# A change to a kernel

A Trainium2 kernel in Tile. Each change is traced through the code before it is run; then its result is given, and at the end why.

## The inputs

From the reference program:

~~~python
D_MODEL = 1024
BATCH = 1
SEQ = 512
DEPTH = 1
GRID_W = 64
CTX_LEN = 256
EPS = 1e-6
GLA_HEADS = 4
GLA_DK = D_MODEL // 2 // GLA_HEADS
GLA_DV = D_MODEL // GLA_HEADS
GLA_QK = GLA_HEADS * GLA_DK
GLA_V = GLA_HEADS * GLA_DV
GLA_RANK = 16
GLA_TAU = 16.0
GLA_CHUNK = 64
SSM_INNER = 2 * D_MODEL
SSM_HEADDIM = 64
SSM_HEADS = SSM_INNER // SSM_HEADDIM
SSM_GROUPS = 4
SSM_HPG = SSM_HEADS // SSM_GROUPS
SSM_STATE = 128
SSM_BC = SSM_GROUPS * SSM_STATE
SSM_CONV = 4
CONV_LEFT = 2
SSM_CONV_DIM = SSM_INNER + 2 * SSM_BC
SSM_CHUNK = 128
D_FF = ((8 * D_MODEL // 3 + 255) // 256) * 256
IN_WIDTHS = (GLA_QK, GLA_QK, GLA_V, GLA_V, GLA_RANK, GLA_RANK,
             SSM_INNER, SSM_INNER, SSM_BC, SSM_BC, SSM_HEADS, SSM_HEADS,
             D_MODEL, D_MODEL)
D_IN = sum(IN_WIDTHS)
kernel_name = "hybrid_gla_ssd_prefix_dit"
_first_inputs = setup_inputs
_narrow_inputs = setup_inputs
~~~

The reference program's inputs, by name, type and shape:

~~~text
x: float32 [1, 512, 1024]
c: float32 [1, 1024]
ctx: float32 [1, 256, 1024]
c_ctx: float32 [1024]
w_ada: float32 [1, 1024, 6144]
b_ada: float32 [1, 6144]
norm1_w: float32 [1, 1024]
w_in: float32 [1, 1024, 10336]
gla_up_f: float32 [1, 16, 512]
gla_bias_f: float32 [1, 512]
gla_up_b: float32 [1, 16, 512]
gla_bias_b: float32 [1, 512]
gla_norm_w: float32 [1, 256]
conv_w: float32 [1, 4, 3072]
conv_b: float32 [1, 3072]
dt_bias_f: float32 [1, 32]
dt_bias_b: float32 [1, 32]
a_log_f: float32 [1, 32]
a_log_b: float32 [1, 32]
d_skip: float32 [1, 32]
ssm_norm_w: float32 [1, 2048]
w_pa: float32 [1, 1024, 1024]
w_pb: float32 [1, 2048, 1024]
w_out: float32 [1, 1024, 1024]
norm2_w: float32 [1, 1024]
w_gate: float32 [1, 1024, 2816]
w_up: float32 [1, 1024, 2816]
w_down: float32 [1, 2816, 1024]
final_norm_w: float32 [1024]
~~~

## The kernel

This version passes the check below. Parts that the changes do not touch are left out, as marked.

~~~python
from contextlib import ExitStack, nullcontext
import concourse.bass as bass
import concourse.tile as tile
from concourse import mybir
from concourse._compat import with_exitstack
F32 = mybir.dt.float32
F32R = mybir.dt.float32r
I32 = mybir.dt.int32
U8 = mybir.dt.uint8
AF = mybir.ActivationFunctionType
ALU = mybir.AluOpType
P = 128
D = 1024
KD = D // P
SEQ = 512
CTX = 256
NT = SEQ + CTX
NCH = SEQ // P
D_FF = 2816
NFF = D_FF // P
HEADS = 4
DK = 128
DV = 256
GROUPS = 4
HPG = 8
EPS = 1e-6
TAU = 16.0
GRID = 64
C_Q, C_K, C_V, C_R, C_LRF, C_LRB = 0, 512, 1024, 2048, 3072, 3088
C_Z, C_XS, C_BM, C_CM, C_DTF, C_DTB = 3104, 5152, 7200, 7712, 8224, 8256
C_GA, C_GB = 8288, 9312
V_CS, V_BADA, V_N1, V_N2, V_CW, V_CB = 0, 16, 64, 72, 80, 176
V_TOT = 200
R_GN, R_DS, R_DTB, R_AL, R_SN, R_FN, R_N2 = 0, 256, 288, 352, 416, 2464, 3488
R_TOT = 4512
M_ID, M_LE, M_GE, M_GT, M_LT, M_ONE = range(6)
M_TOT = 6
LEVELS = (1, 2, 4, 8, 16, 32, 64)
def weight_plan():
    plan = []
    def blk(key, src, r0, nk, c0, nc):
        plan.append((key, src, r0, nk, c0, nc))
# ... lines 43 to 47 left out
    def some_late(n):
        for _ in range(n):
            if late:
                j = late.pop(0)
                blk(("ada", j), "w_ada", 0, 8, j * P, P)
    def gla(h):
        blk(("q", h), "w_in", 0, 8, C_Q + h * DK, P)
        blk(("k", h), "w_in", 0, 8, C_K + h * DK, P)
        for kh in range(2):
            blk(("v", h, kh), "w_in", kh * 512, 4, C_V + h * DV, DV)
        for kh in range(2):
            blk(("r", h, kh), "w_in", kh * 512, 4, C_R + h * DV, DV)
    def ssd(g):
        blk(("bm", g), "w_in", 0, 8, C_BM + g * P, P)
        blk(("cm", g), "w_in", 0, 8, C_CM + g * P, P)
        for j in range(4):
            blk(("xs", g, j), "w_in", 0, 8, C_XS + g * 512 + j * P, P)
        for c in range(2):
            for kh in range(2):
                blk(("z", g, c, kh), "w_in", kh * 512, 4, C_Z + g * 512 + c * 256, 256)
    def pa(pr):
        for c in range(4):
            blk(("pa", pr, c), "w_pa", pr * 512, 4, c * 256, 256)
    def pb(g):
        for c in range(4):
            blk(("pb", g, c), "w_pb", g * 512, 4, c * 256, 256)
# ... lines 74 to 101 left out
PLAN = weight_plan()
WIDX = {b[0]: i for i, b in enumerate(PLAN)}
WSHAPE = {b[0]: (b[3], b[5]) for b in PLAN}
@with_exitstack
def hybrid_layer_kernel(ctx: ExitStack, tc: tile.TileContext, x, xc, wts, vec, rows, up, msk, lvl, out):
    nc = tc.nc
    PSUM = bass.MemoryType.PSUM
    DRAM = bass.MemoryType.DRAM
    top = ctx.enter_context(tc.tile_pool(name="top", bufs=1, side="right"))
    top.tile([P, 120], F32, name="top_pad")
    cst = ctx.enter_context(tc.tile_pool(name="cst", bufs=1))
    cst.tile([P, 104], F32, name="low_pad")
    wp = ctx.enter_context(tc.tile_pool(name="wp", bufs=2))
    sml = ctx.enter_context(tc.tile_pool(name="sml", bufs=2))
    ps = ctx.enter_context(tc.tile_pool(name="ps", bufs=4, space=PSUM))
    dr = ctx.enter_context(tc.tile_pool(name="dr", bufs=1, space=DRAM))
    def mm_bank(name):
        return ps.tile([P, 512], F32, tag="mm", name=name)
    def sm_bank(name):
        return ps.tile([P, 512], F32, tag="sm", name=name)
    vecs = cst.tile([P, V_TOT], F32, name="vecs")
    nc.scalar.dma_start(vecs, vec)
    mkr = cst.tile([P, 5, P], F32R, name="mkr")
    idt = cst.tile([P, P], F32, name="idt")
    le8 = cst.tile([P, P], U8, name="le8")
    one = cst.tile([P, 1], F32, name="one")
    nc.vector.memset(one, 1.0)
    rsm = cst.tile([P, R_DTB], F32, name="rsm")
    nc.gpsimd.dma_start(rsm, rows[0:1, 0:R_DTB].to_broadcast([P, R_DTB]))
    ident = idt[:, :]
    negh = cst.tile([P, 4], F32, name="negh")
    nc.vector.memset(negh, -0.5)
    def rstd_of(ss, n, name):
        w = ss.shape[1]
        v = sml.tile([P, w], F32, tag="rv", name=f"rv_{name}", bufs=4)
        nc.vector.tensor_scalar(v, ss, 1.0 / n, EPS, ALU.mult, ALU.add)
        r = sml.tile([P, w], F32, tag="rr", name=f"rr_{name}", bufs=4)
        nc.gpsimd.tensor_tensor(r, v, negh[:, 0:w], ALU.pow)
        return r
    def load_raw(key):
        nk, ncol = WSHAPE[key]
        t = wp.tile([P, nk, ncol], F32, tag="raw", name="raw_" + "_".join(map(str, key)), bufs=3)
        nc.sync.dma_start(t, wts[WIDX[key]].rearrange("p (k c) -> p k c", k=nk))
        return t
    split_pool = [False]
    in_start = [False]
    def split_w(key, hi, lo, row=None):
        with nullcontext() if in_start[0] else tc.high_priority():
            raw = load_raw(key)
            if row is not None:
                nc.gpsimd.tensor_tensor(raw[:, 0, :], raw[:, 0, :], row, ALU.mult)
            nc.scalar.activation(hi, raw, AF.Copy)
            (nc.gpsimd if split_pool[0] else nc.vector).tensor_tensor(lo, raw, hi.bitcast(F32), ALU.subtract)
        return hi, lo
    ahead = {}
    def load_w(key, row=None):
        if key in ahead:
            return ahead.pop(key)
        nk, ncol = WSHAPE[key]
        nm = "_".join(map(str, key))
        hi = wp.tile([P, nk, ncol], F32R, tag="whi", name="whi_" + nm)
        lo = wp.tile([P, nk, ncol], F32R, tag="wlo", name="wlo_" + nm)
        return split_w(key, hi, lo, row)
    def mm3(out_, aH, aL, bH, bL, start, stop):
        nc.tensor.matmul(out_, aH, bH, start=start, stop=False)
        nc.tensor.matmul(out_, aH, bL, start=False, stop=False)
        nc.tensor.matmul(out_, aL, bH, start=False, stop=stop)
    cs = cst.tile([P, KD, 2], F32, name="cs")
    ada = cst.tile([P, 48, 2], F32, name="ada")
    nc.vector.memset(ada, 0.0)
    def ada_bias(j, pt, w):
        nc.vector.tensor_tensor(ada[:, j, 0:w], pt[:, 0:w], vecs[:, V_BADA + j:V_BADA + j + 1].to_broadcast([P, w]), ALU.add)
    mix = ExitStack()
    hp = ExitStack()
    hpool = hp.enter_context(tc.tile_pool(name="hp", bufs=1, side="right"))
    hH = hpool.tile([P, KD, NT], F32R, name="hH")
    hL = hpool.tile([P, KD, NT], F32R, name="hL")
    s1 = cst.tile([P, KD, 2], F32, name="s1")
    with tc.tile_pool(name="st", bufs=1) as st:
        tcs = st.tile([P, KD, 2], F32, name="tcs")
# ... lines 182 to 184 left out
        nc.vector.scalar_tensor_tensor(cs, tcs, 1.0, craw, ALU.add, ALU.mult)
        nc.vector.tensor_scalar(cs, cs, 0.5, None, ALU.mult)
        csw = st.tile([P, KD, 32], F32, name="csw")
        nc.gpsimd.memset(csw, 0.0)
        nc.gpsimd.tensor_copy(csw[:, :, 0:2], cs)
        xs_ = [st.tile([P, D], F32, name=f"xt_{i}") for i in range(6)]
        xnT = st.tile([P, KD, NT], F32, name="xnT")
        mk = st.tile([P, M_TOT, P], F32, name="mk")
        def load_aw(b):
            ts = []
            for i in range(2):
                n = WIDX[("ada0", b, 2 * i)]
                raw = st.tile([P, 4, 512], F32, tag="aw", name=f"aw_{b}_{i}", bufs=6)
                nc.sync.dma_start(raw.rearrange("p (j k) c -> p j (k c)", j=2), wts[n:n + 2].rearrange("j p c -> p j c"))
                ts.append(raw)
            return ts
        def load_x(i):
            nc.sync.dma_start(xs_[i], x[i * P:(i + 1) * P, :] if i < 4 else xc[(i - 4) * P:(i - 3) * P, :])
        aw = [None] * 4
        nc.sync.dma_start(mk, msk)
        nc.vector.tensor_copy(idt, mk[:, M_ID, :])
        nc.gpsimd.tensor_copy(mkr, mk[:, 1:6, :])
        nc.gpsimd.tensor_copy(le8, mk[:, M_LE, :])
        sel = st.tile([P, 2], F32, name="sel")
# ... lines 209 to 219 left out
        def ada_first(b):
# ... lines 221 to 224 left out
            with tc.high_priority():
                ar = st.tile([P, 512], F32, tag="ar", name=f"ar_{b}", bufs=2)
# ... lines 227 to 232 left out
                for c in range(2):
                    j0 = 8 * c + k0
                    nc.vector.tensor_tensor(ada[:, j0:j0 + 2, :], pv[:, c],
                                            vecs[:, V_BADA + j0:V_BADA + j0 + 2].unsqueeze(2).to_broadcast([P, 2, 2]), ALU.add)
                nc.vector.scalar_tensor_tensor(
                    s1[:, k0:k0 + 2, :], ada[:, 8 + k0:10 + k0, :], 1.0,
                    vecs[:, V_N1 + k0:V_N1 + k0 + 2].unsqueeze(2).to_broadcast([P, 2, 2]), ALU.add, ALU.mult)
        def h_of(b):
            for k in (2 * b, 2 * b + 1):
                for w, t0, n in ((0, 0, SEQ), (1, SEQ, CTX)):
                    xv = xnT[:, k, t0:t0 + n]
                    nc.scalar.activation(hH[:, k, t0:t0 + n], xv, AF.Identity, bias=ada[:, k, w:w + 1], scale=s1[:, k, w:w + 1])
                    nc.vector.tensor_scalar(xv, xv, s1[:, k, w:w + 1], ada[:, k, w:w + 1], ALU.mult, ALU.add)
                nc.vector.tensor_tensor(hL[:, k, :], xnT[:, k, :], hH[:, k, :].bitcast(F32), ALU.subtract)
        for i in range(6):
            sq = st.tile([P, D], F32, tag="sq", name=f"xsq_{i}")
            ss = sml.tile([P, 1], F32, tag="ss", name=f"xss_{i}", bufs=4)
            nc.scalar.activation(sq, xs_[i], AF.Square, accum_out=ss)
            r = rstd_of(ss, D, f"x{i}")
            nc.vector.tensor_scalar(xs_[i], xs_[i], r, None, ALU.mult)
            for half in range(2):
                pt = sm_bank(f"xT_{i}_{half}")
# ... lines 255 to 262 left out
    pj = mix.enter_context(tc.tile_pool(name="pj", bufs=2))
    ch = mix.enter_context(tc.tile_pool(name="ch", bufs=1))
# ... lines 265 to 267 left out
    def some_ada():
# ... lines 269 to 276 left out
        if late:
            j = late.pop(0)
            raw = load_raw(("ada", j))
            nc.gpsimd.tensor_tensor(raw, raw, cs[:, :, 0:1].to_broadcast([P, KD, P]), ALU.mult)
            for n in (4, 2):
                nc.gpsimd.tensor_tensor(raw[:, 0:n, :], raw[:, 0:n, :], raw[:, n:2 * n, :], ALU.add)
            pr_ = sml.tile([P, P], F32, tag="apr", name=f"apr_{j}", bufs=1)
            nc.gpsimd.tensor_tensor(pr_, raw[:, 0, :], raw[:, 1, :], ALU.add)
            half_done.append((j, pr_))
    def proj_cols(key, with_ctx):
# ... lines 287 to 293 left out
        lat = mm_bank("l_" + nm)
        cx = mm_bank("c_" + nm) if with_ctx else None
        for k in range(KD):
            st, sp = k == 0, k == KD - 1
# ... lines 298 to 324 left out
    M = pj.tile([P, NT], F32, tag="cva", name="M")
# ... lines 326 to 330 left out
    early_in = ch.tile([P, 8, 512], F32, tag="y16", name="early_in")
    upr = early_in[0:96, 0:2]
    nc.gpsimd.dma_start(upr, up)
    dtr = early_in[:, 2, 0:P]
    nc.gpsimd.dma_start(dtr, rows[0:1, R_DTB:R_DTB + P].to_broadcast([P, P]))
    U = pj.tile([96, 2, 512], F32R, tag="p4", name="U")
    nc.scalar.activation(U, upr, AF.Copy)
    nc.vector.tensor_tensor(U[32:64], upr[32:64], U[32:64].bitcast(F32), ALU.subtract)
    MS = []
    for d in range(2):
        rs = slice(32 * d, 32 * d + 32)
        m_ = pj.tile([96, NT], F32R, tag="cvt", name=f"MS_{d}")
# ... lines 343 to 346 left out
    lvt = cst.tile([P, 7, P], U8, name="lvt")
    lvf = pj.tile([P, 7, P], F32, tag="p4", name="lvf")
    nc.gpsimd.dma_start(lvf, lvl)
    nc.gpsimd.tensor_copy(lvt, lvf)
    gnh = rsm[:, R_GN:R_GN + DV]
    nc.vector.tensor_scalar(gnh, gnh, 0.5, None, ALU.mult)
    def gla_proj_qk(h):
        lat, _ = proj_cols(("q", h), False)
        qT = pj.tile([P, SEQ], F32, tag="p3", name=f"qT_{h}")
        nc.scalar.activation(qT, lat, AF.Copy, scale=float(DK) ** -0.5)
        big = pj.tile([P, 3072], F32, tag="x12", name=f"kv_{h}")
# ... lines 358 to 369 left out
    def gla_proj_vr(h, qT, vt, kt, kT):
# ... lines 371 to 374 left out
        rw = pj.tile([P, 4, DV], F32, tag="p4", name=f"rw_{h}")
        for b in range(2):
# ... lines 377 to 380 left out
            nc.vector.scalar_tensor_tensor(rv, rv, 1.0, pv, ALU.add, ALU.mult)
            nc.gpsimd.tensor_tensor(rv, rv, gnh.unsqueeze(1).to_broadcast([P, 2, DV]), ALU.mult)
        return qT, vt, kt, kT, rw
    def gla_proj(h):
        return gla_proj_vr(h, *gla_proj_qk(h))
    gdr = dr.tile([P, 2, 2, 6, 512], F32, name="gdr")
    for d in range(2):
        for i in range(6):
            pt = sm_bank(f"pre_{d}_{i}")
            nc.tensor.matmul(pt, MS[d][:, i * P:(i + 1) * P], U[:, d, :], start=True, stop=True)
            e = ch.tile([P, 512], F32, tag="s2", name=f"ge_{d}_{i}", bufs=7)
            nc.scalar.activation(e, pt, AF.Abs)
            nc.scalar.activation(e, e, AF.Exp, scale=-1.0)
            nc.scalar.activation(e, e, AF.Ln, bias=1.0)
            nc.vector.scalar_tensor_tensor(e, pt, 0.0, e, ALU.min, ALU.subtract)
            gh = ch.tile([P, 512], F32R, tag="z", name=f"gh_{d}_{i}", bufs=4)
            gl = ch.tile([P, 512], F32R, tag="E4", name=f"gl_{d}_{i}", bufs=4)
# ... lines 398 to 402 left out
    v = ch.tile(dsh, F32, tag="s2", name="dt_v", bufs=7)
    for b, i0, n in ((0, 0, 4), (1, 4, 2)):
# ... lines 405 to 407 left out
        nc.vector.tensor_tensor(
            v[:, i0:i0 + n, :], pt[:, 0:n * P].rearrange("p (i c) -> p i c", c=P)[:, :, 64:128],
            dtr[:, 0:64].unsqueeze(1).to_broadcast([P, n, 64]), ALU.add)
    def dt_tile(name):
        return ch.tile(dsh, F32, tag="s2", name=name, bufs=7)
    e = dt_tile("dt_e")
    nc.scalar.activation(e, v, AF.Abs)
    nc.scalar.activation(e, e, AF.Exp, scale=-1.0)
    u = dt_tile("dt_u")
    nc.vector.tensor_scalar(u, e, 1.0, None, ALU.add)
    lu = dt_tile("dt_lu")
    nc.scalar.activation(lu, u, AF.Ln)
# ... lines 420 to 426 left out
    dtb = cst.tile([P, 4, 32], F32, name="dtb")
    nc.vector.tensor_copy(dtb, dt[:, 0:4, 32:64])
    ldt = dt_tile("dt_ln")
    nc.vector.tensor_scalar(u, dt, 1e-9, None, ALU.max)
    nc.scalar.activation(ldt, u, AF.Ln)
    small = ch.tile(dsh, I32, tag="s2", name="dt_small", bufs=7)
    nc.vector.tensor_scalar(small, v, -17.0, None, ALU.is_lt)
    nc.vector.copy_predicated(ldt, small, v)
    nA = ch.tile([P, 64], F32, tag="s2", name="nA", bufs=7)
    ln_end = nc.scalar.activation(nA, dtr[:, 64:128], AF.Exp)
    a = dt_tile("dt_a")
    nc.vector.scalar_tensor_tensor(a, dt, -1.0, nA.unsqueeze(1).to_broadcast(dsh), ALU.mult, ALU.mult)
    aH = ch.tile(dsh, F32R, tag="s2", name="dt_aH", bufs=7)
    nc.scalar.activation(aH, a, AF.Copy)
    aL = ch.tile(dsh, F32R, tag="s2", name="dt_aL", bufs=7)
    nc.vector.tensor_tensor(aL, a, aH.bitcast(F32), ALU.subtract)
    def mask_mm(o, m, sl, start=True, stop=True):
        for p_, t in enumerate((aH, aL)):
            nc.tensor.matmul(o, mkr[:, m - 1, :], t[sl], start=(start and p_ == 0), stop=(stop and p_ == 1))
    al = slice(None)
    pc = sm_bank("cum")
    mask_mm(pc[:, 0:128], M_LE, (al, slice(0, 4), slice(0, 32)))
    mask_mm(pc[:, 128:256], M_GE, (al, slice(0, 4), slice(32, 64)))
    mask_mm(pc[:, 256:512], M_ONE, (al, slice(0, 4)))
    cum = ch.tile([P, 2, 4, 32], F32, tag="s2", name="cum", bufs=7)
    nc.vector.tensor_copy(cum, pc[:, 0:256].rearrange("p (d i h) -> p d i h", d=2, i=4))
    etot = cst.tile([P, 4, 64], F32, name="etot")
    nc.scalar.activation(etot, pc[:, 256:512].rearrange("p (i h) -> p i h", i=4), AF.Exp)
    pc2 = sm_bank("suf")
    sf = pc2[:, 0:192].rearrange("p (i h) -> p i h", i=6)
# ... lines 457 to 461 left out
    coef = cst.tile([P, 2, 6, 32], F32, name="coef")
    nc.scalar.activation(coef, pc2[:, 0:384].rearrange("p (d i h) -> p d i h", d=2, i=6), AF.Exp)
    for d in range(2):
        nc.vector.tensor_tensor(coef[:, d], coef[:, d], dt[:, :, 32 * d:32 * d + 32], ALU.mult)
    ebias = cst.tile([P, 2, 4, 32], F32, name="ebias")
    for d in range(2):
        nc.vector.tensor_tensor(ebias[:, d], ldt[:, 0:4, 32 * d:32 * d + 32], cum[:, d], ALU.subtract)
    cdr = dr.tile([2, 4, 32, P], F32, name="cdr")
    for d in range(2):
        pt = sm_bank(f"cumT_{d}")
        nc.tensor.transpose(pt[:, 0:P], cum[:, d].rearrange("p i h -> p (i h)"), ident)
        ct = ch.tile([P, P], F32, tag="s2", name=f"cumT_{d}", bufs=7)
        nc.vector.tensor_copy(ct, pt[:, 0:P])
        nc.gpsimd.dma_start(cdr[d].rearrange("i h t -> (i h) t"), ct)
    ecum = cst.tile([P, 2, 4, 32], F32, name="ecum")
    nc.scalar.activation(ecum, cum, AF.Exp)
    pr = gla_proj(0)
    class Early:
        def __getattr__(self, fn):
            def issue(*args, **kwargs):
                with tc.high_priority():
                    return getattr(nc.tensor, fn)(*args, **kwargs)
            return issue
    early = Early()
    def gla_chain(h, qT, vt, kt, kT, rw, oH, oL):
        def s2(name, shape=(P, SEQ)):
            return ch.tile(list(shape), F32, tag="s2", name=f"{name}_{h}", bufs=7)
        cm, kd = [], []
        for d, mc, ms, n0, far, near in ((0, M_LE, M_GT, 0, 4, 5), (1, M_GE, M_LT, 1, 5, 4)):
            tag = ("cva", "cvt")[d]
            gp = []
            for p_ in range(2):
                gd = pj.tile([P, 6, DK], F32R, tag=tag, name=f"g_{h}_{d}_{p_}")
# ... lines 495 to 512 left out
            kk = pj.tile([P, 5, DK], F32, tag=tag, name=f"kd_{h}_{d}")
            nc.scalar.activation(kk[:, 0:3, :], px[:, 0:384].rearrange("p (i c) -> p i c", c=DK), AF.Exp, scale=1.0 / TAU)
            nc.scalar.activation(kk[:, 3:5, :], py[:, 0:256].rearrange("p (i c) -> p i c", c=DK), AF.Exp, scale=1.0 / TAU)
            nc.vector.tensor_tensor(kk[:, 0:3, :], kk[:, 0:3, :], kt[:, n0:n0 + 3, :], ALU.mult)
            nc.vector.tensor_tensor(kk[:, 3:5, :], kk[:, 3:5, :], kt[:, 4:6, :], ALU.mult)
            kd.append(kk)
        qd = []
        tot = sml.tile([P, 2, 4], F32, tag="gtot", name=f"gtot_{h}", bufs=2)
        for d in range(2):
            q_ = s2(f"qd{d}")
            nc.scalar.activation(q_, cm[d], AF.Exp)
            col = P - 1 if d == 0 else 0
            nc.vector.tensor_copy(tot[:, d, :], q_.rearrange("p (n t) -> p n t", t=P)[:, :, col])
            nc.vector.tensor_tensor(q_, q_, qT, ALU.mult)
            qd.append(q_)
        S = [ch.tile([P, 2, DV], F32, tag="z", name=f"S_{h}_{n}", bufs=4) for n in range(NCH)]
        for d, order in ((0, (0, 1, 2, 3)), (1, (3, 2, 1, 0))):
            n0 = 0 if d == 0 else 1
            pt = sm_bank(f"S0_{h}_{d}")
            early.matmul(pt[:, 0:DV], kd[d][:, 3, :], vt[:, 4, :], start=True, stop=False)
            early.matmul(pt[:, 0:DV], kd[d][:, 4, :], vt[:, 5, :], start=False, stop=True)
            nc.scalar.activation(S[order[0]][:, d, :], pt[:, 0:DV], AF.Copy)
            for a_, b_ in zip(order[:-1], order[1:]):
                pt = sm_bank(f"S_{h}_{d}_{b_}")
                early.matmul(pt[:, 0:DV], kd[d][:, a_ - n0, :], vt[:, a_, :], start=True, stop=True)
                nc.vector.scalar_tensor_tensor(S[b_][:, d, :], S[a_][:, d, :], tot[:, d, a_:a_ + 1], pt[:, 0:DV],
                                               ALU.mult, ALU.add)
        att = s2("att", (P, NCH, P))
        pt = sm_bank(f"dg_{h}")
        for n in range(NCH):
            tk = slice(n * P, (n + 1) * P)
            early.matmul(pt[:, tk], kT[:, tk], qT[:, tk], start=True, stop=True)
        nc.vector.scalar_tensor_tensor(att, pt.rearrange("p (n t) -> p n t", t=P), 2.0,
                                       ident.unsqueeze(1).to_broadcast([P, NCH, P]), ALU.mult, ALU.mult)
        for li, c in enumerate(LEVELS):
            nb = SEQ // (2 * c)
            eq = ch.tile([P, SEQ], F32, tag="E4", name=f"eq_{h}_{c}", bufs=4)
            vw = lambda t: t.rearrange("p (b s c) -> p b s c", s=2, c=c)
            Pv, Sv, qv = vw(cm[0]), vw(cm[1]), vw(eq)
            Pm = Pv[:, :, 0, c - 1:c].to_broadcast([P, nb, c])
            Sm = Sv[:, :, 1, 0:1].to_broadcast([P, nb, c])
            nc.vector.tensor_tensor(qv[:, :, 1, :], Pv[:, :, 1, :], Pm, ALU.subtract)
            nc.vector.tensor_tensor(qv[:, :, 0, :], Sv[:, :, 0, :], Sm, ALU.subtract)
            nc.scalar.activation(eq, eq, AF.Exp)
            nc.vector.tensor_tensor(eq, eq, qT, ALU.mult)
            if c > 1:
                ke = ch.tile([P, SEQ], F32, tag="E4", name=f"ek_{h}_{c}", bufs=4)
                kv_ = vw(ke)
                nc.vector.tensor_tensor(kv_[:, :, 0, :], Pm, Pv[:, :, 0, :], ALU.subtract)
                nc.vector.tensor_tensor(kv_[:, :, 1, :], Sm, Sv[:, :, 1, :], ALU.subtract)
                nc.scalar.activation(ke, ke, AF.Exp)
                nc.vector.tensor_tensor(ke, ke, kT[:, 0:SEQ], ALU.mult)
            else:
                ke = kT
            pt = sm_bank(f"lv_{h}_{c}")
            for n in range(NCH):
                tk = slice(n * P, (n + 1) * P)
                early.matmul(pt[:, tk], ke[:, tk], eq[:, tk], start=True, stop=True)
            nc.vector.copy_predicated(att, lvt[:, li, :].unsqueeze(1).to_broadcast([P, NCH, P]),
                                      pt.rearrange("p (n t) -> p n t", t=P))
        ob_ = []
        ss = sml.tile([P, NCH], F32, tag="oss", name=f"oss_{h}")
        on = []
        for n in range(NCH):
            tk = slice(n * P, (n + 1) * P)
            if n % 2 == 0:
                po = sm_bank(f"o_{h}_{n}")
            o = po[:, (n % 2) * DV:(n % 2 + 1) * DV]
            early.matmul(o, qd[0][:, tk], S[n][:, 0, :], start=True, stop=False)
            early.matmul(o, qd[1][:, tk], S[n][:, 1, :], start=False, stop=False)
            early.matmul(o, att[:, n, :], vt[:, n, :], start=False, stop=True)
            ob_.append(o)
            if n % 2 == 0:
                on2 = s2(f"on{n}")
            on.append(on2[:, (n % 2) * DV:(n % 2 + 1) * DV])
            nc.scalar.activation(on[n], o, AF.Square, accum_out=ss[:, n:n + 1])
        r = rstd_of(ss, DV, f"o{h}")
        for n in range(NCH):
            tk = slice(n * P, (n + 1) * P)
            nc.vector.scalar_tensor_tensor(on[n], ob_[n], r[:, n:n + 1], rw[:, n, :], ALU.mult, ALU.mult)
            if n % 2 == 0:
                pt2 = sm_bank(f"oT_{h}_{n}")
            pt = pt2[:, (n % 2) * DV:(n % 2 + 1) * DV]
            for j in range(2):
                early.transpose(pt[:, j * P:(j + 1) * P], on[n][:, j * P:(j + 1) * P], ident)
            dst = (slice(None), slice(2 * (h % 2), 2 * (h % 2) + 2), tk)
            pv = pt.rearrange("p (j t) -> p j t", t=P)
            nc.scalar.activation(oH[dst], pv, AF.Copy)
            nc.vector.tensor_tensor(oL[dst], pv, oH[dst].bitcast(F32), ALU.subtract)
    def proj_back(keyf, aH, aL, acc, first, done=None):
        for c in range(4):
            hi, lo = load_w(keyf(c))
            for jj in range(2):
                j = 2 * c + jj
                cl = slice(jj * P, (jj + 1) * P)
                pt = mm_bank("pb_" + "_".join(map(str, keyf(c))) + f"_{jj}")
                for k in range(4):
                    nc.tensor.matmul(pt, hi[:, k, cl], aH[:, k, :], start=(k == 0), stop=False)
                    nc.tensor.matmul(pt, hi[:, k, cl], aL[:, k, :], start=False, stop=False)
                    nc.tensor.matmul(pt, lo[:, k, cl], aH[:, k, :], start=False, stop=(k == 3))
                if first:
                    nc.scalar.activation(acc[:, j, :], pt, AF.Copy)
                else:
                    nc.vector.tensor_tensor(acc[:, j, :], acc[:, j, :], pt, ALU.add)
                if done is not None:
                    done(j)
    nc.vector.tensor_scalar(vecs[:, V_CW:V_TOT], vecs[:, V_CW:V_TOT], 0.5, None, ALU.mult)
    cwh = vecs[:, V_CW:V_CW + 96].rearrange("p (t j) -> p t j", j=4)
    cbh = vecs[:, V_CB:V_CB + 24]
    def conv_silu(ti, lat, cx, name, dst=None):
        with tc.high_priority():
            n = SEQ if cx is None else NT
            acc = pj.tile([P, NT], F32, tag="cva", name=f"cv_{name}")
            w = lambda j: cwh[:, ti, j:j + 1]
            parts = [(lat, acc[:, 0:SEQ], SEQ // GRID, GRID)]
            if cx is not None:
                parts.append((cx[:, 0:CTX], acc[:, SEQ:NT], 1, CTX))
            for src, a_, nr, ln in parts:
                nc.scalar.activation(a_, src, AF.Identity, bias=cbh[:, ti:ti + 1], scale=w(2))
                sv = src.rearrange("p (r t) -> p r t", t=ln)
                av = a_.rearrange("p (r t) -> p r t", t=ln)
                for j, sh in ((0, 2), (1, 1), (3, -1)):
                    so = slice(0, ln - sh) if sh > 0 else slice(-sh, ln)
                    do = slice(sh, ln) if sh > 0 else slice(0, ln + sh)
                    nc.vector.scalar_tensor_tensor(av[:, :, do], sv[:, :, so], w(j), av[:, :, do], ALU.mult, ALU.add)
            th = pj.tile([P, NT], F32, tag="cvt", name=f"ct_{name}")
            nc.scalar.activation(th[:, 0:n], acc[:, 0:n], AF.Tanh)
            o = th[:, 0:n] if dst is None else dst
            nc.vector.scalar_tensor_tensor(o, th[:, 0:n], 1.0, acc[:, 0:n], ALU.add, ALU.mult)
            return o
    def to_rows(src, dst, name):
        for b, i0, n in ((0, 0, 4), (1, 4, 2)):
            pt = sm_bank(f"tr_{name}_{b}")
            for i in range(n):
                nc.tensor.transpose(pt[:, i * P:(i + 1) * P], src[:, (i0 + i) * P:(i0 + i + 1) * P], ident)
            nc.scalar.activation(dst[:, i0:i0 + n, :], pt[:, 0:n * P].rearrange("p (i c) -> p i c", c=P), AF.Copy)
    def ssd_proj(g):
        bc = pj.tile([P, 2, SEQ], F32, tag="p4", name=f"bc_{g}")
        lat, cx = proj_cols(("bm", g), True)
        bT = conv_silu(6 * g + 4, lat, cx, f"b_{g}")
        nc.gpsimd.tensor_copy(bc[:, 0, :], bT[:, 0:SEQ])
        bt = pj.tile([P, 6, P], F32, tag="p3", name=f"bt_{g}")
        to_rows(bT, bt, f"b_{g}")
        lat, _ = proj_cols(("cm", g), False)
        conv_silu(6 * g + 5, lat, None, f"c_{g}", dst=bc[:, 1, :])
        xt = pj.tile([P, 6, 512], F32, tag="x12", name=f"x_{g}")
        for j in range(4):
            lat, cx = proj_cols(("xs", g, j), True)
            xT = conv_silu(6 * g + j, lat, cx, f"x_{g}_{j}")
            to_rows(xT, xt[:, :, j * P:(j + 1) * P], f"x_{g}_{j}")
        z = [ch.tile([P, 512], F32, tag="z", name=f"z_{g}_{i}", bufs=4) for i in range(4)]
        for c in range(2):
            banks = proj_rows(lambda kh: ("z", g, c, kh), 4)
            for i in range(4):
                pv = banks[i // 2][:, (i % 2) * 256:(i % 2) * 256 + 256]
                zv = z[i][:, c * 256:(c + 1) * 256]
                nc.scalar.activation(zv, pv, AF.Tanh, scale=0.5)
                nc.vector.scalar_tensor_tensor(zv, zv, 1.0, pv, ALU.add, ALU.mult)
        return bc, bt, xt, z
    def ssd_chain(g, bc, bt, xt, z, yH, yL):
        hs = slice(g * HPG, (g + 1) * HPG)
        def s2(name, shape=(P, 512)):
            return ch.tile(list(shape), F32, tag="s2", name=f"{name}_{g}", bufs=7)
        v8 = lambda t: t.rearrange("p (e c) -> p e c", c=64)
        b8 = lambda t: t.unsqueeze(2).to_broadcast([P, HPG, 64])
        snw = sml.tile([P, 512], F32, tag="snw", name=f"snw_{g}", bufs=1)
        nc.sync.dma_start(snw, rows[0:1, R_SN + g * 512:R_SN + (g + 1) * 512].to_broadcast([P, 512]))
        nc.vector.tensor_scalar(snw, snw, 0.5, None, ALU.mult)
        def state_in(tiles, d, name):
            pt = sm_bank(f"st_{g}_{name}")
            for i, tl in enumerate(tiles):
                xc_ = s2(f"xc_{name}_{i}")
                (nc.gpsimd if i == 1 else nc.vector).tensor_tensor(v8(xc_), v8(xt[:, tl, :]), b8(coef[:, d, tl, hs]), ALU.mult)
                early.matmul(pt, bt[:, tl, :], xc_, start=(i == 0), stop=(i == len(tiles) - 1))
            return pt
        def step_state(S, n, d, name):
            pt = state_in((n,), d, name)
            Sn = s2(f"S_{name}")
            nc.gpsimd.tensor_tensor(v8(Sn), v8(S), b8(etot[:, n, 32 * d + g * HPG:32 * d + (g + 1) * HPG]), ALU.mult)
            nc.vector.tensor_tensor(Sn, Sn, pt, ALU.add)
            return Sn
        Sb = [None] * NCH
        pt = state_in((4, 5), 1, "b3")
        Sb[3] = s2("S_b3")
        nc.scalar.activation(Sb[3], pt, AF.Copy)
        for n in (3, 2, 1):
            Sb[n - 1] = step_state(Sb[n], n, 1, f"b{n - 1}")
        pt = state_in((4, 5), 0, "f0")
        Sf = s2("S_f0")
        nc.scalar.activation(Sf, pt, AF.Copy)
        for n in range(NCH):
            tk = slice(n * P, (n + 1) * P)
            EH = HPG // 2
            Eh = []
            for hf in range(2):
                E = []
                hh = slice(g * HPG + hf * EH, g * HPG + (hf + 1) * EH)
                for d in range(2):
                    ed = ch.tile([P, EH, P], F32, tag="E4", name=f"E_{g}_{n}_{hf}_{d}", bufs=4)
                    nc.sync.dma_start(ed, cdr[d, n, hh, :].unsqueeze(0).to_broadcast([P, EH, P]))
                    nc.vector.tensor_tensor(ed, ed, ebias[:, d, n, hh].unsqueeze(2).to_broadcast([P, EH, P]), ALU.add)
                    E.append(ed)
                nc.vector.copy_predicated(E[1], le8.unsqueeze(1).to_broadcast([P, EH, P]), E[0])
                nc.scalar.activation(E[1], E[1], AF.Exp)
                Eh.append(E[1])
            pcb = sm_bank(f"cb_{g}_{n}")
            early.matmul(pcb[:, 0:P], bc[:, 0, tk], bc[:, 1, tk], start=True, stop=True)
            cb = sml.tile([P, P], F32, tag="cb", name=f"cbs_{g}_{n}")
            nc.scalar.activation(cb, pcb[:, 0:P], AF.Copy)
            for hf in range(2):
                nc.vector.tensor_tensor(Eh[hf], Eh[hf], cb.unsqueeze(1).to_broadcast([P, EH, P]), ALU.mult)
            cbd = sml.tile([P, 1], F32, tag="cbd", name=f"cbd_{g}_{n}")
            nc.vector.scalar_tensor_tensor(pcb[:, P:2 * P], cb, 1.0, ident, ALU.mult, ALU.mult, accum_out=cbd)
            gam = sml.tile([P, HPG], F32, tag="gam", name=f"gam_{g}_{n}")
            nc.vector.scalar_tensor_tensor(gam, dtb[:, n, hs], cbd,
                                           rsm[:, R_DS + g * HPG:R_DS + (g + 1) * HPG], ALU.mult, ALU.add)
            py = sm_bank(f"y_{g}_{n}")
            for e_ in range(HPG):
                early.matmul(py[:, e_ * 64:(e_ + 1) * 64], Eh[e_ // EH][:, e_ % EH, :], xt[:, n, e_ * 64:(e_ + 1) * 64],
                                 start=True, stop=True)
            y = s2(f"y{n}")
            nc.gpsimd.tensor_tensor(v8(y), v8(xt[:, n, :]), b8(gam), ALU.mult)
            for d, S in ((0, Sf), (1, Sb[n])):
                pi = sm_bank(f"yi_{g}_{n}_{d}")
                early.matmul(pi, bc[:, 1, tk], S, start=True, stop=True)
                yi = s2(f"yi{n}{d}")
                nc.vector.tensor_tensor(v8(yi), v8(pi), b8(ecum[:, d, n, hs]), ALU.mult)
                nc.vector.tensor_tensor(y, y, yi, ALU.add)
            nc.vector.tensor_tensor(y, y, py, ALU.add)
            nc.vector.tensor_tensor(y, y, z[n], ALU.mult)
            if n < NCH - 1:
                Sf = step_state(Sf, n, 0, f"f{n + 1}")
            ss = sml.tile([P, 1], F32, tag="ss", name=f"yss_{g}_{n}", bufs=4)
            nc.scalar.activation(py, y, AF.Square, accum_out=ss)
            r = rstd_of(ss, 4 * 512, f"y{g}{n}")
            nc.vector.scalar_tensor_tensor(y, y, r, snw, ALU.mult, ALU.mult)
            pt = sm_bank(f"yT_{g}_{n}")
            for j in range(4):
                early.transpose(pt[:, j * P:(j + 1) * P], y[:, j * P:(j + 1) * P], ident)
            pv = pt.rearrange("p (j t) -> p j t", t=P)
            nc.scalar.activation(yH[:, :, tk], pv, AF.Copy)
            nc.vector.tensor_tensor(yL[:, :, tk], pv, yH[:, :, tk].bitcast(F32), ALU.subtract)
    def back_pair(name):
        t = ch.tile([P, 2, 4, SEQ], F32R, tag="h16", name=name)
        return t[:, 0], t[:, 1]
    acc_a = ch.tile([P, 8, SEQ], F32, tag="y16", name="acc_a")
    ydr = dr.tile([P, 8, SEQ], F32, name="ydr")
    tdr = dr.tile([P, 8, 2, SEQ], F32, name="tdr")
    n_early = [0]
    def early_gate():
        j = n_early[0]
        n_early[0] += 1
        for i, key in enumerate(("ga", "gb")):
            lat, _ = proj_cols((key, j), False)
            tg = pj.tile([P, SEQ], F32, tag=("cva", "cvt")[i], name=f"tg_{j}_{i}")
            nc.scalar.activation(tg, lat, AF.Tanh, scale=0.5)
            nc.sync.dma_start(tdr[:, j, i], tg)
    oH0, oL0 = back_pair("oT_0")
    gla_chain(0, *pr, oH0, oL0)
    pr = gla_proj(1)
    gla_chain(1, *pr, oH0, oL0)
    pr = gla_proj(2)
    early_gate()
    proj_back(lambda c: ("pa", 0, c), oH0, oL0, acc_a, True)
    oH1, oL1 = back_pair("oT_1")
    gla_chain(2, *pr, oH1, oL1)
    pr = gla_proj(3)
    early_gate()
    gla_chain(3, *pr, oH1, oL1)
    split_pool[0] = True
    sp = ssd_proj(0)
    proj_back(lambda c: ("pa", 1, c), oH1, oL1, acc_a, False)
    nc.gpsimd.dma_start(ydr, acc_a)
    yy = back_pair("yT_0")
    ssd_chain(0, *sp, *yy)
    acc_b = ch.tile([P, 8, SEQ], F32, tag="y16", name="acc_b")
    sp = ssd_proj(1)
    proj_back(lambda c: ("pb", 0, c), *yy, acc_b, True)
    yy = back_pair("yT_1")
    ssd_chain(1, *sp, *yy)
    sp = ssd_proj(2)
    proj_back(lambda c: ("pb", 1, c), *yy, acc_b, False)
    yy = back_pair("yT_2")
    ssd_chain(2, *sp, *yy)
    sp = ssd_proj(3)
    proj_back(lambda c: ("pb", 2, c), *yy, acc_b, False)
    yy = back_pair("yT_3")
    ssd_chain(3, *sp, *yy)
    split_pool[0] = False
    for j in range(n_early[0], 8):
        ya = pj.tile([P, SEQ], F32, tag="cva", name=f"ya_{j}")
        nc.sync.dma_start(ya, ydr[:, j, :])
        lat, _ = proj_cols(("ga", j), False)
        tg = pj.tile([P, 2, SEQ], F32, tag="p4", name=f"tg_{j}")
        nc.scalar.activation(tg[:, 0, :], lat, AF.Tanh, scale=0.5)
        nc.vector.scalar_tensor_tensor(tg[:, 0, :], tg[:, 0, :], 1.0, ya, ALU.add, ALU.mult)
        lat, _ = proj_cols(("gb", j), False)
        nc.scalar.activation(tg[:, 1, :], lat, AF.Tanh, scale=0.5)
        nc.gpsimd.dma_start(tdr[:, j], tg)
    while late or half_done:
        some_ada()
    pt = sm_bank("adaT")
    nc.tensor.transpose(pt[0:96, 0:P], ada.rearrange("p j t -> p (j t)"), ident)
    adT = ch.tile([96, P], F32, tag="s2", name="adT", bufs=7)
    nc.vector.tensor_copy(adT, pt[0:96, 0:P])
    adr = dr.tile([96, P], F32, name="adr")
    nc.gpsimd.dma_start(adr, adT)
    arow = adr.rearrange("(j t) p -> t j p", t=2)
    g1r = pj.tile([P, D], F32, tag="p4", name="g1r")
    nc.sync.dma_start(g1r.rearrange("p (j c) -> p j c", c=P), arow[0:1, 16:24, :].to_broadcast([P, 8, P]))
    def half_rows(name, j0):
        ts = []
        for c in range(2):
            t = ch.tile([P, 512], F32, tag="s2", name=f"{name}_{c}", bufs=7)
            nc.sync.dma_start(t.rearrange("p (j c) -> p j c", c=P), arow[0:1, j0 + 4 * c:j0 + 4 * c + 4, :].to_broadcast([P, 4, P]))
            ts.append(t)
        return ts
    sh2 = half_rows("sh2", 24)
    sc2 = half_rows("sc2", 32)
    for c in range(2):
        n2 = ch.tile([P, 512], F32, tag="s2", name=f"n2_{c}", bufs=7)
        nc.sync.dma_start(n2, rows[0:1, R_N2 + c * 512:R_N2 + (c + 1) * 512].to_broadcast([P, 512]))
        nc.vector.scalar_tensor_tensor(sc2[c], sc2[c], 1.0, n2, ALU.add, ALU.mult)
    hp.close()
    f2 = ctx.enter_context(tc.tile_pool(name="f2", bufs=1, side="right"))
    hres = [f2.tile([P, D], F32, name=f"hres_{i}") for i in range(4)]
    for i in range(4):
        nc.sync.dma_start(hres[i], x[i * P:(i + 1) * P, :])
    mt = pj.tile([P, 3072], F32R, tag="x12", name="mt_0")
    mt2 = pj.tile([P, 3072], F32R, tag="x12", name="mt_1")
    mH = [mt[:, 512 * i:512 * (i + 1)] for i in range(6)] + [mt2[:, 512 * i:512 * (i + 1)] for i in range(2)]
    mL = [mt2[:, 512 * (i + 2):512 * (i + 3)] for i in range(4)]
    mL += [pj.tile([P, SEQ], F32R, tag="p3", name=f"mL_{i}") for i in range(2)]
    mL += [pj.tile([P, SEQ], F32R, tag="cvt", name=f"mLb_{i}") for i in range(2)]
    def merge(j):
        ta, tb = (ch.tile([P, SEQ], F32, tag="E4", name=f"tgm_{j}_{i}", bufs=4) for i in range(2))
        nc.sync.dma_start(ta, tdr[:, j, 0])
        nc.sync.dma_start(tb, tdr[:, j, 1])
        if j < n_early[0]:
            ya = ch.tile([P, SEQ], F32, tag="E4", name=f"yam_{j}", bufs=4)
            nc.sync.dma_start(ya, ydr[:, j, :])
            nc.vector.scalar_tensor_tensor(ta, ta, 1.0, ya, ALU.add, ALU.mult)
        nc.vector.scalar_tensor_tensor(tb, tb, 1.0, acc_b[:, j, :], ALU.add, ALU.mult)
        nc.gpsimd.tensor_tensor(ta, ta, tb, ALU.add)
        nc.scalar.activation(mH[j], ta, AF.Copy, scale=0.5)
        nc.vector.scalar_tensor_tensor(mL[j], ta, 0.5, mH[j].bitcast(F32), ALU.mult, ALU.subtract)
    proj_back(lambda c: ("pb", 3, c), *yy, acc_b, False, done=merge)
    ob = [[(sm_bank if i < 2 else mm_bank)(f"ob_{i}_{c}") for c in range(2)] for i in range(4)]
    def rows_mm(bank, aH, aL, k, i, hi, lo, c, last):
        tk = slice(i * P, (i + 1) * P)
        cl = slice(c * 512, (c + 1) * 512)
        mm3(bank[i][c], aH[k][:, tk], aL[k][:, tk], hi[:, cl], lo[:, cl], k == 0, k == last)
    for k in range(4):
        hi, lo = load_w(("out", k), g1r)
        for i in range(4):
            for c in range(2):
                rows_mm(ob, mH, mL, k, i, hi[:, 0], lo[:, 0], c, 7)
    ow = [load_w(("out", k), g1r) for k in (4, 5)]
    w67 = ch.tile([P, 4, 1024], F32R, tag="h16", name="w67")
    for n, k in enumerate((6, 7)):
        ow.append(split_w(("out", k), w67[:, 2 * n:2 * n + 1, :], w67[:, 2 * n + 1:2 * n + 2, :], g1r))
    h2H = f2.tile([P, KD, SEQ], F32R, tag="hH", name="h2H")
    h2L = f2.tile([P, KD, SEQ], F32R, tag="hL", name="h2L")
    for i in range(4):
        for c in range(2):
            for n in range(4):
                rows_mm(ob, mH, mL, 4 + n, i, ow[n][0][:, 0], ow[n][1][:, 0], c, 7)
        sq = sml.tile([P, 2], F32, tag="sq2", name=f"hss_{i}")
        for c in range(2):
            cl = slice(c * 512, (c + 1) * 512)
            nc.vector.tensor_tensor(hres[i][:, cl], hres[i][:, cl], ob[i][c], ALU.add)
            o = ch.tile([P, 512], F32, tag="z", name=f"o_{i}_{c}", bufs=4)
            nc.scalar.activation(o, hres[i][:, cl], AF.Square, accum_out=sq[:, c:c + 1])
        ss = sml.tile([P, 1], F32, tag="ss", name=f"hs_{i}", bufs=4)
        with tc.high_priority():
            nc.vector.tensor_tensor(ss, sq[:, 0:1], sq[:, 1:2], ALU.add)
            r = rstd_of(ss, D, f"h{i}")
        for half in range(2):
            xn = ch.tile([P, 512], F32, tag="z", name=f"hn_{i}_{half}", bufs=4)
            nc.vector.scalar_tensor_tensor(xn, hres[i][:, half * 512:(half + 1) * 512], r, sc2[half], ALU.mult, ALU.mult)
            (nc.gpsimd if (i, half) == (2, 1) else nc.vector).tensor_tensor(xn, xn, sh2[half], ALU.add)
            pt = sm_bank(f"hT_{i}_{half}")
            for k in range(4):
                nc.tensor.transpose(pt[:, k * P:(k + 1) * P], xn[:, k * P:(k + 1) * P], ident)
            dst = (slice(None), slice(half * 4, half * 4 + 4), slice(i * P, (i + 1) * P))
            pv = pt.rearrange("p (k t) -> p k t", t=P)
            nc.scalar.activation(h2H[dst], pv, AF.Copy)
            nc.vector.tensor_tensor(h2L[dst], pv, h2H[dst].bitcast(F32), ALU.subtract)
    tc.keep_in_program_order(nc.scalar.preload_act_table_set("silu_and_others"))
    yw = ch.tile([P, 4, KD, P], F32R, tag="y16", name="w_up")
    split_pool[0] = True
    for j in range(2):
        ahead[("gate", j)] = load_w(("gate", j))
        ahead[("up", j)] = split_w(("up", j), yw[:, 2 * j], yw[:, 2 * j + 1])
    split_pool[0] = False
    mix.close()
    fp = ctx.enter_context(tc.tile_pool(name="fp", bufs=1))
    fH = fp.tile([P, NFF, SEQ], F32R, name="fH")
    fL = fp.tile([P, NFF, SEQ], F32R, name="fL")
    late += range(40, 48)
    fnr = fp.tile([P, D], F32, name="fnr")
    nc.sync.dma_start(fnr, rows[0:1, R_FN:R_FN + D].to_broadcast([P, D]))
    for j0, nj in [(0, 2)] + [(j, 1) for j in range(2, NFF)]:
        js = range(j0, j0 + nj)
# ... lines 917 to 927 left out
        for j in js:
            if nj == 2:
                f = sml.tile([P, SEQ], F32, tag="snw", name=f"f_{j}", bufs=1)
            else:
                f = fp.tile([P, SEQ], F32, tag="f32", name=f"f_{j}", bufs=2)
# ... lines 933 to 941 left out
    adT2 = fp.tile([16, P], F32, name="adT2")
    nc.vector.tensor_copy(adT2, pt[0:16, 0:P])
    adr2 = dr.tile([16, P], F32, name="adr2")
    nc.gpsimd.dma_start(adr2, adT2)
    g2r = fp.tile([P, D], F32, name="g2r")
    nc.sync.dma_start(g2r.rearrange("p (j c) -> p j c", c=P),
                      adr2.rearrange("(j t) p -> t j p", t=2)[0:1].to_broadcast([P, 8, P]))
    fHk = [fH[:, k, :] for k in range(NFF)]
    fLk = [fL[:, k, :] for k in range(NFF)]
# ... lines 951 to 957 left out
    we = [f2.tile([P, 4, 1024], F32R, tag=t, name="w" + t) for t in ("hH", "hL")]
    for n in range(4):
        dw.append(split_w(("down", K0 + 2 + n), we[0][:, n:n + 1, :], we[1][:, n:n + 1, :]))
    for i in range(4):
        last = i == 3
        pieces = [(0, 512), (512, 256), (768, 256)] if last else [(0, 512), (512, 512)]
        sq = sml.tile([P, len(pieces)], F32, tag=f"sq{len(pieces)}", name=f"fss_{i}")
        tk = slice(i * P, (i + 1) * P)
        def add_gated(acc, c0, w, name):
            o = fp.tile([P, 512], F32, tag="f32", name=name, bufs=2)[:, 0:w]
            nc.vector.tensor_tensor(o, acc, g2r[:, c0:c0 + w], ALU.mult)
            nc.vector.tensor_tensor(hres[i][:, c0:c0 + w], hres[i][:, c0:c0 + w], o, ALU.add)
            return o
# ... lines 971 to 986 left out
        ss = sml.tile([P, 1], F32, tag="ss", name=f"fs_{i}", bufs=4)
# ... lines 988 to 991 left out
        for c in range(2):
            cl = slice(c * 512, (c + 1) * 512)
            o = fp.tile([P, 512], F32, tag="fo", name=f"fin_{i}_{c}", bufs=2)
# ... lines 995 to 998 left out
            else:
                nc.vector.tensor_scalar(o, hres[i][:, cl], r, None, ALU.mult)
            (nc.scalar if last and c else nc.sync).dma_start(out[tk, cl], o)
def lay_out(inputs):
# ... lines 1003 to 1037 left out
    for d, n in enumerate("fb"):
        for r in (0, 32, 64):
            up[r:r + 16, d], up[r + 16, d] = a["gla_up_" + n][0], a["gla_bias_" + n][0]
    i, j = np.arange(P)[:, None], np.arange(P)[None, :]
    msk = np.stack([i == j, i <= j, i >= j, i > j, i < j, np.ones((P, P), bool)], 1).astype(f32)
    lvl = np.stack([(i // (2 * c) == j // (2 * c)) & (i // c != j // c) for c in LEVELS], 1).astype(f32)
    return {"x": np.ascontiguousarray(a["x"][0]), "xc": np.ascontiguousarray(a["ctx"][0]), "wts": wts, "vec": vec,
            "rows": np.ascontiguousarray(rows), "up": up, "msk": msk, "lvl": lvl}
def kernel(**inputs):
# ... lines 1047 to 1051 left out
    for name, arr in lay_out(inputs).items():
        arrays[f"in_{name}_dram"] = arr
        args.append(nc.dram_tensor(f"in_{name}_dram", arr.shape, mybir.dt.from_np(arr.dtype), kind="ExternalInput").ap())
    args.append(nc.dram_tensor("out_0_dram", (SEQ, D), F32, kind="ExternalOutput").ap())
# ... lines 1056 to 1060 left out
~~~

## The check

Each version is built for the chip and then run in the instruction-level simulator with its race detector on. The run must end, and the outputs must be finite and agree with the reference within bounds. A version can fail by a data race, a semaphore race, a deadlock, NaN or inf, wrong values, a read of memory that it has not written, or a refusal by the build. The simulator fills memory that was never written with NaN and refuses most reads of bytes that still belong to an earlier tile. Tile gives a tile its slot at its first write; tiles of one tag take their slots in the order in which the code first writes them, while other ready work may be reordered; a deadlock over slots is found when the kernel is built.

## Change 1, to the kernel above

~~~diff
--- before.py
+++ after.py
@@ -710,10 +710,11 @@
                 for d in range(2):
                     ed = ch.tile([P, EH, P], F32, tag="E4", name=f"E_{g}_{n}_{hf}_{d}", bufs=4)
                     nc.sync.dma_start(ed, cdr[d, n, hh, :].unsqueeze(0).to_broadcast([P, EH, P]))
-                    nc.vector.tensor_tensor(ed, ed, ebias[:, d, n, hh].unsqueeze(2).to_broadcast([P, EH, P]), ALU.add)
+                    for e_ in range(EH):
+                        b_ = g * HPG + hf * EH + e_
+                        nc.scalar.activation(ed[:, e_, :], ed[:, e_, :], AF.Exp, bias=ebias[:, d, n, b_:b_ + 1])
                     E.append(ed)
                 nc.vector.copy_predicated(E[1], le8.unsqueeze(1).to_broadcast([P, EH, P]), E[0])
-                nc.scalar.activation(E[1], E[1], AF.Exp)
                 Eh.append(E[1])
             pcb = sm_bank(f"cb_{g}_{n}")
             early.matmul(pcb[:, 0:P], bc[:, 0, tk], bc[:, 1, tk], start=True, stop=True)
~~~

### Trace

1. The diff, in one hunk inside `ssd_chain`, in the loops over `n`, `hf` and `d`.
 - Removed: the VectorE add of `ebias[:, d, n, hh]` into `ed` (tag `E4`, bufs=4, shape [128, 4, 128]).
 - Added: four ScalarE Exp activations per `ed`, in place, each on `ed[:, e_, :]` with bias `ebias[:, d, n, b_:b_ + 1]`.
 - Removed: `nc.scalar.activation(E[1], E[1], AF.Exp)`, which followed the select.
 - No PSUM bank, pool tag, tile or hand-written semaphore changes.

2. Are the indices right? `b_ = g * HPG + hf * EH + e_`.
 - g=0, hf=0: b_ = 0..3, and `hh` is 0:4.
 - g=1, hf=1: b_ = 12..15, and `hh` is 12:16.
 - g=3, hf=1: b_ = 28..31, the last of 32 columns.
 The DMA fills `ed[:, e_, :]` with row `cdr[d, n, hh[e_], :]`, so head and bias agree on every trip.

3. Is the operand legal? `ebias` is `cst.tile([P, 2, 4, 32], F32)`. Three free indices leave [128, 1], a per-partition pointer, and ScalarE accepts SBUF input, output and bias. As the Trainium skill states, an ACTIVATE computes func(scale * in + bias), so one Exp replaces the add and the Exp. `ebias` is written for both d before `ssd_chain`, at `ldt[:, 0:4, ...] - cum[:, d]`.

4. Ordering and slots. The removed add carried VectorE's wait on the `ed` DMA. The first Exp on each slice now takes a RAW edge to that DMA, and `copy_predicated` takes edges to eight Exps. Tile draws these from the accesses. The later VectorE multiply by `cb` follows the select through the same tile. First writes in `E4` are still the DMAs, in the order (hf0,d0), (hf0,d1), (hf1,d0), (hf1,d1). That makes four tiles in four slots per n. At n=1 the slots come back after `early.matmul(py...)` has read `Eh`, and the `E[0]` tiles come back after their selects. No new cycle appears. The ScalarE neighbour `cb` copy touches other bytes.

5. Does the select still choose the same elements? `le8` is 1 where i <= j, with i the partition (source step s) and j the free index (target t). `copy_predicated(E[1], le8, E[0])` puts the forward value at s <= t and keeps the backward value at s > t. Exp acts per element, so selecting after it gives the same finite results on the kept halves.

6. What does Exp now see on the discarded halves? For d=0, `mask_mm(pc[:, 0:128], M_LE, ...)` gives the inclusive sum cum_t = sum of a over i <= t, with a = -dt*exp(A_log), so a <= 0. The argument is cum_t - cum_s + ln dt_s.
 - Kept, s=0, t=127: a negative sum plus ln dt, safe.
 - Middle, s=64, t=63: -a_64 + ln dt, small.
 - Discarded, s=127, t=0: plus the sum of |a| over 127 steps.
 For d=1 the `M_GE` suffix sum mirrors this, with positive arguments at s < t. Previously these positions were overwritten or ignored before Exp, and only negative decays reached it.

7. Can that reach fp32 overflow, near 88.7? It needs a mean |a| of about 0.7 over 127 steps, plus |ln dt|. With dt = 0.06 and exp(A_log) = 16, |a| = 0.96, the sum is 122, ln dt is -2.8, and the argument is about 119, which overflows. The draws of `A_log` and the dt bias are not printed, so these figures are an example. There are 32 heads, two directions and four chunks, so one strong head suffices. No clamp stands between DMA and Exp.

8. Does an inf reach the output? `copy_predicated` replaces rather than multiplies. Infs in `E[1]` at s < t are overwritten, and infs in `E[0]` at s > t are never copied, so the py matmul sees finite numbers. The inf is confined to ScalarE's write and the select's input. Elsewhere the code avoids even a discarded non-finite value: `nc.vector.tensor_scalar(u, dt, 1e-9, None, ALU.max)` precedes Ln although `copy_predicated(ldt, small, v)` replaces those tiny entries. Whether the check objects to a transient inf is not settled by the printed lines, but an inf on the way is a listed failure.

9. Weighing. Indices, legality, slots, ordering and kept values all close. The one exposed point is Exp on the unselected triangles, where the exponent is a positive sum over up to 127 steps. Expected first failure: inf written by the new Exp in `ed`. A pass remains possible if decays are mild or only outputs are examined, because the select discards those elements.

Verdict before the run: it produces NaN or inf (chance of passing: 36 in 100).

### Result

The version produced NaN or inf.

~~~text
NonfiniteError: dt.float32@E_0_0_0_0_4626_set:[[512, 128], [1, 128]]_acted has 3221 nonfinite elements, 19.659423828125%
~~~

## Trying a fix

Steps 6, 7 and 9 found it: `E_0_0_0_0` is g, n, hf, d all 0, and 3221 of one slice's 16384 elements (19.66 %) are nonfinite. The exponent must meet only selected arguments, so the bias stays on ScalarE and Exp follows `copy_predicated`.

~~~diff
--- before.py
+++ after.py
@@ -713,7 +713,8 @@
                     for e_ in range(EH):
                         b_ = g * HPG + hf * EH + e_
-                        nc.scalar.activation(ed[:, e_, :], ed[:, e_, :], AF.Exp, bias=ebias[:, d, n, b_:b_ + 1])
+                        nc.scalar.activation(ed[:, e_, :], ed[:, e_, :], AF.Identity, bias=ebias[:, d, n, b_:b_ + 1])
                     E.append(ed)
                 nc.vector.copy_predicated(E[1], le8.unsqueeze(1).to_broadcast([P, EH, P]), E[0])
+                nc.scalar.activation(E[1], E[1], AF.Exp)
                 Eh.append(E[1])
             pcb = sm_bank(f"cb_{g}_{n}")
~~~

Identity leaves finite sums in both triangles, and the select removes the large positive ones before Exp, so the kept arguments are at most ln dt apart from rounding. The biased add stays off VectorE. Each half now has eight Identity activations and one Exp, in place, with four `E4` tiles per n and no new space. The remaining risk is a scheduling effect of the added ScalarE work, and it is small. Chance of passing: 93 in 100.

The patched version passed the check.

The pass confirms that Exp after the select leaves nothing nonfinite for the check; the patched version was not run on a chip. It cures the overflow, keeps the bias add on ScalarE, and gives up fusing that add with Exp. "must meet only selected arguments" is too strong: a cap on the discarded arguments would also keep Exp finite. That the kept arguments stay at or below ln dt rests on dt being nonnegative, and the lines that compute dt (420 to 426) are left out.

## Why change 1 failed

The rule that decides the case is that a nonfinite value which a ScalarE activation writes fails the check, even where nothing later uses it; the message reports the values at the Exp's write, and the printed select shows that they would be discarded. Before the change, `copy_predicated` discarded the growing exponents ahead of the one Exp. In the code the infs are overwritten in `E[1]` or never copied from `E[0]`, so the same arithmetic on a chip would likely give correct outputs: only the checker objects (not run).

The trace in hindsight. Steps 6 and 7 decided it. Step 7's numbers recount: 127 × 0.96 = 121.92, less 2.81 gives about 119, above 88.7. Its dt and `A_log` values were an admitted example, since the draws are not printed; the message confirms nonfinite values in the first tile. Step 8 left open whether a transient inf counts, and the result settles that it does. Step 5's "gives the same finite results on the kept halves" holds by the code. The slot count in step 4 holds too, and the patched version leaves it as it was.

To carry over. When an Exp, or another activation that can give a nonfinite value, is moved ahead of a select, work out its result on the discarded elements too, because this check rejects a nonfinite value that an activation writes even if it is later overwritten.
